# A change to a kernel

A Trainium2 kernel in raw Bass for eight cores. Each change is traced through the code before it is run; then its result is given, and at the end why.

## The inputs

From the reference program:

~~~python
D_MODEL = 1024
BATCH = 16
SEQ = 2048
DEPTH = 2
HEAD_DIM_A = 64
N_HEADS_A = 6
D_A = N_HEADS_A * HEAD_DIM_A
HEAD_DIM_B = 96
N_HEADS_B = 4
D_B = N_HEADS_B * HEAD_DIM_B
POOL_WINDOWS = (2, 4, 8, 16)
N_GROUPS_C = len(POOL_WINDOWS)
GROUP_DIM_C = 64
D_C = N_GROUPS_C * GROUP_DIM_C
D_MIX = D_A + D_B + D_C
D_IN = 2 * D_A + 2 * D_B + D_C
CONV_WIDTH = 31
CHUNK = 128
D_FF = ((8 * D_MODEL // 3 + 255) // 256) * 256
RMS_EPS = 1e-6
LN_EPS = 1e-5
kernel_name = "hybrid_conv_gmlp_pool_block"
def setup_inputs(seed: int = 0) -> dict:
    key = jax.random.key(seed)
    ks = jax.random.split(key, 20)
    n = lambda k, shape, s: jax.random.normal(k, shape, jnp.float32) * s
    L = DEPTH
    return {
        "x": n(ks[0], (BATCH, SEQ, D_MODEL), 1.0),
        "norm1_g": 1.0 + n(ks[1], (L, D_MODEL), 0.02),
        "w_in": n(ks[2], (L, D_MODEL, D_IN), D_MODEL ** -0.5),
        "conv_w": n(ks[3], (L, CONV_WIDTH, D_A), CONV_WIDTH ** -0.5),
        "conv_b": n(ks[4], (L, D_A), 0.01),
        "conv_ln_g": 1.0 + n(ks[5], (L, D_A), 0.02),
        "conv_ln_b": n(ks[6], (L, D_A), 0.01),
        "w_pw": n(ks[7], (L, D_A, D_A), D_A ** -0.5),
        "sg_ln_g": 1.0 + n(ks[8], (L, D_B), 0.02),
        "sg_ln_b": n(ks[9], (L, D_B), 0.01),
        "w_s": n(ks[10], (L, N_HEADS_B, CHUNK, CHUNK), CHUNK ** -0.5),
        "b_s": 1.0 + n(ks[11], (L, N_HEADS_B, CHUNK), 0.02),
        "w_pool": n(ks[12], (L, N_GROUPS_C, GROUP_DIM_C, GROUP_DIM_C), GROUP_DIM_C ** -0.5),
        "pool_scale": 1.0 + n(ks[13], (L, D_C), 0.02),
        "w_out": n(ks[14], (L, D_MIX, D_MODEL), D_MIX ** -0.5),
        "norm2_g": 1.0 + n(ks[15], (L, D_MODEL), 0.02),
        "w_gate_up": n(ks[16], (L, D_MODEL, 2 * D_FF), D_MODEL ** -0.5),
        "w_down": n(ks[17], (L, D_FF, D_MODEL), D_FF ** -0.5),
        "final_g": 1.0 + n(ks[18], (D_MODEL,), 0.02),
    }
~~~

## The kernel

This version passes the check below. Parts that the changes do not touch are left out, as marked.

~~~python
import numpy as np
import concourse.bass as bass
import concourse.mybir as mybir
from concourse.bass_utils import run_bass_kernel_spmd
F32 = mybir.dt.float32
BF16 = mybir.dt.bfloat16
AF = mybir.ActivationFunctionType
ALU = mybir.AluOpType
D = 1024
S = 2048
NT = 512
NJ = S // NT
NTC = S // 128
DA = 384
# ... lines 15 to 20 left out
CW = 31
ZH = 16
W = ZH + NT
NB = S // 32
NG = DA // 4
# ... lines 26 to 28 left out
CHUNKS = [(0, 6), (6, 6), (12, 6), (18, 4)]
LASTC = len(CHUNKS) - 1
# ... lines 31 to 38 stand in the diff
PIECES = [[(0, 64, 0), (64, 32, 0), (96, 32, 1)], [(0, 64, 1), (64, 64, 2)], [(0, 32, 2), (32, 32, 3), (64, 64, 3)]]
BSROWS = [(0, 0, 96, 0), (0, 96, 32, 1), (1, 0, 64, 1), (1, 64, 64, 2), (2, 0, 32, 2), (2, 32, 96, 3)]
class Count:
    def __init__(self, nc, name, values, step=1):
        self.sem = nc.alloc_semaphore(name)
        self.step = step
        self.n = 0
        self.known = bool(values.get("complete"))
        self.values = values.setdefault(name, {})
    def up(self, *event):
        self.n += self.step
        self.values[event] = self.n
        return self.sem
    def at(self, *event):
        return self.values[event] if self.known else self.values.get(event, self.step)
# ... lines 54 to 56 left out
        self.of = values.setdefault("bank_of", {})
# ... lines 58 to 66 left out
        self.of[group] = i
# ... lines 68 to 70 left out
        return i, self.counts[name].sem, self.counts[name].at("bank", *prev)
# ... lines 72 to 76 left out
def build_pass(nseq, L, values):
    nc = bass.Bass("TRN2", target_bir_lowering=False)
    def din(name, shape):
        return nc.dram_tensor(name, list(shape), F32, kind="ExternalInput").ap()
# ... lines 81 to 83 left out
    conv_w_d = din("conv_w", [L, CW, DA])
# ... lines 85 to 100 left out
    toe_d = nc.dram_tensor("toe_scratch", [L, 24, 128, 1024], BF16).ap()
# ... lines 102 to 104 left out
    def alloc(name, shape, dt, at=None):
        nbytes = int(np.prod(shape[1:])) * (4 if dt == F32 else 2)
        nbytes = (nbytes + 31) // 32 * 32
        c = cur if at is None else at
        off = c[0]
        c[0] += nbytes
        assert c[0] <= (top if at is None else at[1]), (name, c, top)
        return nc.alloc_sbuf_tensor_at(name, list(shape), dt, offset=off)
# ... lines 113 to 127 left out
    lna = alloc("lna", [128, 4, 10], F32)
# ... lines 129 to 131 left out
    rU = region(16384)
    rR = region(24800)
    rA = region(24576)
    rD = region(12288)
    rZ = region(8448)
    bT = alloc("bT", [128, 3, 128], F32)
    rT = region(6144)
    rC = region(6144)
    hT = alloc("hT", [128, NJ, 8, NT], BF16, rH())
# ... lines 141 to 144 left out
    pbuf = alloc("pbuf", [128, NB + 1, NG], BF16, c)
# ... lines 146 to 151 left out
    yst = [alloc("yst%d" % i, [128, 4, DA], BF16, cA) for i in range(2)]
    ctk = [alloc("ct0", [128, 4, DA], F32, c), alloc("ct1", [128, 4, DA], F32, rC())]
    wsT = alloc("wsT", [128, 4, 128], BF16, c)
    cbT = alloc("cbT", [128, NG], F32, c)
    act = alloc("act", [128, 6, S], BF16, rA())
    c = rD()
# ... lines 158 to 165 stand in the diff
    wpl = alloc("wpl", [128, 2, 128], BF16, c)
    wplT = alloc("wplT", [128, 2, 128], BF16, c)
    wd = alloc("wd", [128, 6, D], BF16, rD())
# ... lines 169 to 186 left out
    ck = [alloc("ck0", [128, 64, NG], BF16, rA()), alloc("ck1", [128, 64, NG], BF16, rH(16384))]
    ckG = alloc("ckG", [128, 64, NG], BF16, rG())
    c = rC()
    stgC = [alloc("stgC%d" % i, [128, 4, 2, 128], BF16, c) for i in range(3)]
# ... lines 191 to 201 stand in the diff
    dv_ = Count(nc, "dve", values)
    ac_ = Count(nc, "act", values)
    gp_ = Count(nc, "pool", values)
    counts = {"pe": pe_, "dve": dv_, "act": ac_, "pool": gp_}
# ... lines 206 to 209 left out
    d_wl = Count(nc, "dma_wl", values, 16 * 4)
    d_tw = [Count(nc, "dma_toewr%d" % i, values, 16) for i in range(2)]
# ... lines 212 to 215 left out
    d_ws = Count(nc, "dma_ws", values, 16)
    d_gf = Count(nc, "dma_gf", values, 16)
    d_wag = [Count(nc, "dma_wag%d" % i, values, 16) for i in range(2)]
    d_wuvz = [Count(nc, "dma_wuvz%d" % i, values, 16) for i in range(3)]
    d_wpw = Count(nc, "dma_wpw", values, 16)
    d_wpl = Count(nc, "dma_wpl", values, 16 * 4)
    d_wo = Count(nc, "dma_wo", values, 16 * 3)
    d_p = [Count(nc, "dma_p%d" % i, values, 16 * 16) for i in range(NJ)]
    d_ct = [Count(nc, "dma_ct%d" % i, values, 16 * 16) for i in range(NJ)]
    d_toe = [Count(nc, "dma_toe%d" % i, values, 16) for i in range(NTOE)]
    d_ring = [Count(nc, "dma_ring%d" % i, values, 32) for i in range(NRING)]
    d_wd = Count(nc, "dma_wd", values, 16)
# ... lines 228 to 236 left out
    def hb_of(tag, tc):
        return hb_edge[tc % 2] if edge(tag) else hb_main[tc % 4]
# ... lines 239 to 241 left out
    def edge(tag):
        return tag[0] == 1 and tag[2] == 0 and tag[1] > 0
    def hb_on_act(tag, tc):
        return tc % 2 == 1 if tag[0] == 1 else tc % 4 == 3
# ... lines 246 to 255 stand in the diff
            if sem is not None:
# ... lines 257 to 263 left out
        def norm_tr(tag, tc):
            i = group("T", tag, tc)
            if hb_on_act(tag, tc):
                e.wait_ge(ac_.sem, ac_.at("hb", tag, tc))
            else:
                e.wait_ge(gp_.sem, gp_.at("hb", tag, tc))
            for k in range(8):
                ins = e.transpose(bankb[i][:, k * 128:(k + 1) * 128], hb_of(tag, tc)[:, k * 128:(k + 1) * 128], identb[:])
            ins.then_inc(pe_.up("T", tag, tc), 1)
        def ag(s, l, tc):
            j, q = tc // 4, tc % 4
            e.wait_ge(dv_.sem, dv_.at("bank", "T", (1, s, l), tc))
# ... lines 276 to 309 left out
            e.wait_ge(ac_.sem, ac_.at("bank", "plT", s, l))
# ... lines 311 to 328 left out
        def conv(s, l, n):
            if n is None:
                return
            i = group("cv", s, l, n)
            if n == 0:
                for j in range(NJ):
                    e.wait_ge(d_p[j].sem, d_p[j].at(s, l))
                e.wait_ge(gp_.sem, gp_.at("pad", s, l))
            for half in range(2):
                sl = (2 * n + half) % NTOE
                e.wait_ge(d_toe[sl].sem, d_toe[sl].at(s, l, 2 * n + half))
# ... lines 340 to 390 left out
                    e.wait_ge(ac_.sem, ac_.at("bank", "wc", s, l, 1, 1))
# ... lines 392 to 395 left out
                        e.wait_ge(ac_.sem, ac_.at("bank", "YA", s, l, j, 2))
# ... lines 397 to 399 left out
        def gate_up(s, l, f, j):
# ... lines 401 to 405 left out
            if f == 0:
                e.wait_ge(dv_.sem, dv_.at("bank", "T", (2, s, l), 4 * j + 3))
            for t, nm in enumerate(("gate", "up")):
                i = group(nm, s, l, f, j)
                run(bank[i][:], [(ring[sl][:, t, k, fc], hT[:, j, k, :]) for k in range(8)]).then_inc(
                    pe_.up(nm, s, l, f, j), 1)
# ... lines 412 to 423 stand in the diff
                run(bank[i][:], [(act[:, fi, tok], wd[:, fi, h * 512:(h + 1) * 512]) for fi in range(nf)]).then_inc(
                    pe_.up("dn", s, l, ci, tc, h), 1)
        e.wait_ge(dv_.sem, dv_.at("band"))
        e.wait_ge(d_wl.sem, d_wl.at())
        for l in range(L):
            for n in range(13):
                i = group("ck", l, n)
                for idx in range(5 * n, min(5 * n + 5, 64)):
                    o = 63 - idx % 32 - 32 * (idx // 32)
                    for c4 in range(4):
                        ps = slice(32 * c4, 32 * c4 + 32)
                        ins = e.matmul(bank[i][ps, (idx - 5 * n) * NG:(idx - 5 * n + 1) * NG], band[ps, o:o + 32],
                                       wl4[ps, l, :], start=True, stop=True)
                ins.then_inc(pe_.up("ck", l, n), 1)
# ... lines 438 to 441 left out
            e.transpose(bank[i][:, 0:NPV], pvst[l][0:NPV, :], identF[0:NPV, 0:NPV]).then_inc(pe_.up("pv", l), 1)
# ... lines 443 to 449 stand in the diff
            for tc in range(NTC):
                ag(s, l, tc)
                if tc + lead < NTC:
                    norm_tr(t1, tc + lead)
# ... lines 454 to 470 left out
            nx = next_of(s, l)
            for ci, (f0, nf) in enumerate(CHUNKS):
                if ci < LASTC:
                    for f in range(f0, f0 + nf):
                        for j in range(NJ):
# ... lines 476 to 478 left out
                            if f == 0 and j == 1:
                                norm_tr(t2, 14)
                                norm_tr(t2, 15)
                    for tc in range(NTC):
                        down(s, l, ci, tc)
                else:
# ... lines 485 to 497 stand in the diff
            if tag == (1, 0, 0) and tc == 8:
                e.wait_ge(d_ck.sem, d_ck.at("out"))
            g = pv[:, tag[2], (PV_G1 if tag[0] == 1 else PV_G2):][:, 0:8]
            e.wait_ge(pe_.sem, pe_.at("T", tag, tc))
            e.tensor_tensor(out=hT[:, j, :, q * 128:(q + 1) * 128],
                            in0=bankb[BK("T", tag, tc)].rearrange("p (k t) -> p k t", t=128),
                            in1=g.unsqueeze(2).broadcast_to([128, 8, 128]), op=ALU.mult).then_inc(
                BK.free("dve", "T", tag, tc), 1)
# ... lines 506 to 511 left out
                    e.wait_ge(pe_.sem, pe_.at("dn", *prev_of(s, l), LASTC, NTC - 1, 1))
            e.wait_ge(ac_.sem, ac_.at("bank", "g", s, l, tc))
# ... lines 514 to 533 left out
            ln_stats(lnv, vg, lambda q: (ac_.sem, ac_.at("bank", "v", s, l, j, q)), ("lnv", s, l, j))
        def ln_a(s, l, j):
            e.wait_ge(d_ct[j].sem, d_ct[j].at(s, l))
            if j > 0:
                e.wait_ge(ac_.sem, ac_.at("cn", s, l, j - 1, 3))
            ln_stats(lna, ctk[j % 2], lambda q: (d_ct[j].sem, d_ct[j].at(s, l)), ("lna", s, l, j))
# ... lines 540 to 547 left out
            e.wait_ge(ac_.sem, ac_.at("bank", "u", s, l, j, 2))
            for c in range(3):
                e.wait_ge(dv_.sem, dv_.at("bank", "s", s, l, j, c))
# ... lines 551 to 568 left out
            e.wait_ge(ac_.sem, ac_.at("bank", "z", s, l, j, 1))
# ... lines 570 to 598 left out
        def add_x(tc, h, *grp):
            e.wait_ge(pe_.sem, pe_.at(*grp))
            xs = x[:, tc, h * 512:(h + 1) * 512]
            e.tensor_tensor(out=xs, in0=xs, in1=bank[BK(*grp)][:], op=ALU.add).then_inc(BK.free("dve", *grp), 1)
        def final(s, tc):
            tag = (3, s, 0)
            if tc >= 2:
                e.wait_ge(d_out[tc % 2].sem, d_out[tc % 2].at(s, tc - 2))
            if tc == 0:
                e.wait_ge(d_gf.sem, d_gf.at(s))
# ... lines 609 to 620 stand in the diff
            ps = slice(32 * c4, 32 * c4 + 32)
            e.tensor_copy(out=band[ps, 33:65], in_=identF[ps, 32 * c4:32 * c4 + 32]).then_inc(dv_.up("band"), 1)
        for l in range(L):
            for n in range(0, 13, 2):
                w = min(5, 64 - 5 * n)
                e.wait_ge(pe_.sem, pe_.at("ck", l, n))
                e.tensor_copy(out=ck[l][:, 5 * n:5 * n + w, :].rearrange("p i g -> p (i g)"),
                              in_=bank[BK("ck", l, n)][:, 0:w * NG]).then_inc(BK.free("dve", "ck", l, n), 1)
        def expand(r):
# ... lines 630 to 643 stand in the diff
        e.wait_ge(gp_.sem, gp_.at("iota"))
# ... lines 645 to 650 left out
        e.wait_ge(dv_.sem, dv_.at("bank", "pv", L - 1))
# ... lines 652 to 670 stand in the diff
                if j == NJ - 1:
                    ln_a(s, l, 0)
# ... lines 673 to 684 left out
                    conv_put(s, l, conv_at(s, l, j, "z", m))
# ... lines 686 to 700 stand in the diff
            n = 0
            for ci, (f0, nf) in enumerate(CHUNKS):
                order = [(f, j) for f in range(f0, f0 + nf) for j in range(NJ)]
                if ci == LASTC:
                    order = [(f, j) for j in range(NJ) for f in range(f0, f0 + nf)]
                for f, j in order:
                    e.wait_ge(ac_.sem, ac_.at("bank", "gate", s, l, f, j))
                    e.wait_ge(pe_.sem, pe_.at("up", s, l, f, j))
# ... lines 709 to 714 left out
                    if f == 0 and j == 1:
                        norm_put(t2, 14)
                        norm_put(t2, 15)
# ... lines 718 to 759 stand in the diff
                e.wait_ge(dv_.sem, dv_.at("bank", "a", s, l, tc - 2))
            elif tc == 0:
                if prev_of(s, l) is not None:
                    e.wait_ge(pe_.sem, pe_.at("dn", *prev_of(s, l), LASTC, NTC - 1, 1))
            e.activation(out=sg[tc % 2][:], in_=bank[BK("g", s, l, tc)][:, 0:DA], func=AF.Sigmoid).then_inc(
# ... lines 765 to 769 left out
        def prep_w(s, l):
# ... lines 771 to 775 left out
            for m in range(2):
                up = BK.free("act", "plT", s, l) if m == 1 else ac_.up("plTp", s, l)
                e.activation(out=wplT[:, m, :], in_=bankb[BK("plT", s, l)][:, m * 128:(m + 1) * 128], func=AF.Copy,
                             scale=pvc(l, PV_PS + m)).then_inc(up, 1)
        def fold_w(s, l):
            for h in range(2):
                hc = slice(h * 512, (h + 1) * 512)
                e.wait_ge(pe_.sem, pe_.at("wa", s, l, h, 2))
                for ic in range(3):
                    e.activation(out=w_out[:, ic, hc], in_=bank[BK("wa", s, l, h, ic)][:], func=AF.Copy).then_inc(
                        BK.free("act", "wa", s, l, h, ic), 1)
                for m in range(2):
                    e.wait_ge(pe_.sem, pe_.at("wc", s, l, h, m))
                    e.activation(out=w_out[:, 6 + m, hc], in_=bank[BK("wc", s, l, h, m)][:], func=AF.Copy).then_inc(
                        BK.free("act", "wc", s, l, h, m), 1)
        def uvz(s, l, j):
            if j > 0:
                e.wait_ge(ac_.sem, ac_.at("vn", s, l, j - 1, 3))
            for q in range(4):
                e.wait_ge(pe_.sem, pe_.at("v", s, l, j, q))
                e.activation(out=vg[:, q, :], in_=bank[BK("v", s, l, j, q)][:, 0:DB], func=AF.Gelu).then_inc(
                    BK.free("act", "v", s, l, j, q), 1)
            if j == NJ - 1:
                cn_apply(s, l, 0)
            if j > 0:
                e.wait_ge(dv_.sem, dv_.at("yc", s, l, j - 1))
                e.activation(out=zc[:, :, 0:ZH], in_=zc[:, :, NT:NT + ZH], func=AF.Copy).then_inc(
# ... lines 803 to 826 left out
        def cn_apply(s, l, j):
            e.wait_ge(gp_.sem, gp_.at("lna", s, l, j))
            if j >= 2:
                e.wait_ge(pe_.sem, pe_.at("YA", s, l, j - 2, 2))
            for q in range(4):
                e.activation(out=cn[j % 2][:, q, :], in_=ctk[j % 2][:, q, :], func=AF.Identity, scale=lna[:, q, 8:9],
                             bias=lna[:, q, 9:10]).then_inc(ac_.up("cn", s, l, j, q), 1)
        def ya_put(s, l, j):
            for c in range(3):
                e.wait_ge(pe_.sem, pe_.at("YA", s, l, j, c))
                e.activation(out=hT[:, j, c, :], in_=bankb[BK("YA", s, l, j, c)][:, 0:NT], func=AF.Silu,
                             scale=pvc(l, PV_LNG + c), bias=pvc(l, PV_LNB + c)).then_inc(
# ... lines 839 to 855 stand in the diff
# ... lines 856 to 858 left out
            for c4 in range(4):
                ps = slice(32 * c4, 32 * c4 + 32)
# ... lines 861 to 863 left out
        for l in range(L):
            for n in range(1, 13, 2):
                w = min(5, 64 - 5 * n)
                e.wait_ge(pe_.sem, pe_.at("ck", l, n))
                e.activation(out=ck[l][:, 5 * n:5 * n + w, :].rearrange("p i g -> p (i g)"),
                             in_=bank[BK("ck", l, n)][:, 0:w * NG], func=AF.Copy).then_inc(
                    BK.free("act", "ck", l, n), 1)
        for s, l in SL:
            t1 = (1, s, l)
# ... lines 873 to 898 stand in the diff
# ... lines 899 to 901 left out
# ... lines 902 to 907 stand in the diff
                e.wait_ge(dv_.sem, dv_.at("bank", "wo", s, l, tc, 1))
# ... lines 909 to 915 stand in the diff
            hb_act(t2, 15)
            nx = next_of(s, l)
            n = 0
            hist = []
            for ci, (f0, nf) in enumerate(CHUNKS):
# ... lines 921 to 923 left out
                for f, j in order:
                    e.wait_ge(pe_.sem, pe_.at("gate", s, l, f, j))
                    if n >= 2:
                        e.wait_ge(dv_.sem, dv_.at("bank", "up", s, l, *hist[n - 2]))
# ... lines 928 to 931 left out
                    if l + 1 < L and s == 0 and 4 <= n - 1 < 28:
# ... lines 933 to 952 stand in the diff
            e.wait_ge(ac_.sem, ac_.at("sq", tag, tc))
            e.tensor_scalar(out=rsd[:, kind, tc:tc + 1], in0=ssq[:, kind, tc:tc + 1], scalar1=RMS_EPS, scalar2=None,
                            op0=ALU.add).then_inc(gp_.up("ms", tag, tc), 1)
            e.wait_ge(gp_.sem, gp_.at("ms", tag, tc))
            e.tensor_tensor(out=rsd[:, kind, tc:tc + 1], in0=rsd[:, kind, tc:tc + 1], in1=mhalf[:, 0:1],
                            op=ALU.pow).then_inc(gp_.up("rstd", tag, tc), 1)
        def ln_scale(name, buf, s, l, j):
            e.wait_ge(dv_.sem, dv_.at("st", name, s, l, j))
            e.tensor_tensor(out=buf[:, :, 8:9], in0=buf[:, :, 8:9], in1=mhalf[:].unsqueeze(2),
                            op=ALU.pow).then_inc(gp_.up("lr", name, s, l, j), 1)
            e.wait_ge(gp_.sem, gp_.at("lr", name, s, l, j))
            e.tensor_tensor(out=buf[:, :, 9:10], in0=buf[:, :, 9:10], in1=buf[:, :, 8:9],
                            op=ALU.mult).then_inc(gp_.up(name, s, l, j), 1)
        def hb_scale(tag, tc):
            rstd(tag, tc)
# ... lines 968 to 973 stand in the diff
            wv = w_in_d[l].rearrange("(k p) c -> p k c", p=128)
            for h in range(2):
                e.dma_start(out=w_ag[:, :, h * DA:(h + 1) * DA], in_=wv[:, :, h * DA:(h + 1) * DA]).then_inc(
                    d_wag[h].up(s, l), 16)
        def load_win_uvz(s, l):
            wv = w_in_d[l].rearrange("(k p) c -> p k c", p=128)
            for b, (c0, c1) in enumerate(((384, 768), (768, 1024), (0, 384))):
                e.dma_start(out=w_uvz[:, :, c0:c1], in_=wv[:, :, 768 + c0:768 + c1]).then_inc(d_wuvz[b].up(s, l), 16)
        def load_ws(s, l):
            e.dma_start(out=wsst[:], in_=w_s_d[l].rearrange("h t s -> t h s")).then_inc(d_ws.up(s, l), 16)
        def load_pw(s, l):
# ... lines 985 to 988 left out
            for g in range(4):
# ... lines 990 to 995 stand in the diff
# ... lines 996 to 1005 left out
        def load_wd(s, l, ci):
            f0, nf = CHUNKS[ci]
# ... lines 1008 to 1019 stand in the diff
        e.affine_select(out=identF[:], in_=onesF[:], pattern=[[-1, 128]], compare_op=ALU.is_equal, fill=0.0, base=0,
# ... lines 1021 to 1027 stand in the diff
            e.iota(invc[:, m, :], [[1, ZH]], base=1, channel_multiplier=0,
                   allow_small_or_imprecise_dtypes=True).then_inc(gp_.up("iota"), 1)
        e.wait_ge(gp_.sem, gp_.at("mhalf"))
        for s, l in SL:
            t1 = (1, s, l)
            pr = prev_of(s, l)
            if pr is None:
                for tc in range(0, 4, 2):
                    rstd(t1, tc)
                    rstd(t1, tc + 1)
                    e.wait_ge(gp_.sem, gp_.at("rstd", t1, tc))
                    e.tensor_scalar(out=hb_of(t1, tc)[:], in0=x[:, tc, :], scalar1=rsd[:, 1, tc:tc + 1], scalar2=None,
# ... lines 1040 to 1055 stand in the diff
                e.wait_ge(pe_.sem, pe_.at("dn", *pr, LASTC, NTC - 1, 1))
                e.memset(pbuf[:, 0, :], 0.0).then_inc(gp_.up("pad", s, l), 1)
# ... lines 1058 to 1064 stand in the diff
                    for i in range(3):
                        e.wait_ge(d_tw1[i].sem, d_tw1[i].at(21 + i))
                load_pw(s, l)
            e.wait_ge(ac_.sem, ac_.at("bank", "ws", s, l))
            if l == 0 and s > 0:
                for i in range(2):
                    e.wait_ge(d_out[i].sem, d_out[i].at(s - 1, NTC - 2 + i))
# ... lines 1072 to 1093 stand in the diff
                e.wait_ge(d_ct[3].sem, d_ct[3].at(s, l))
                load_win_uvz(*nx)
                if l + 1 < L and s == 0:
                    e.wait_ge(ac_.sem, ac_.at("cn", s, l, NJ - 1, 3))
# ... lines 1098 to 1102 left out
            for ci, (f0, nf) in enumerate(CHUNKS):
                if ci < LASTC:
                    for fp in range(f0 // 2, (f0 + nf) // 2):
                        if fp + NRING < NFP:
                            e.wait_ge(pe_.sem, pe_.at("up", s, l, 2 * fp + 1, NJ - 1))
                            load_ring(s, l, fp + NRING)
                    e.wait_ge(pe_.sem, pe_.at("dn", s, l, ci, NTC - 1, 1))
                    load_wd(s, l, ci + 1)
                    if ci == 0 and l + 1 < L and s == 0:
                        e.wait_ge(ac_.sem, ac_.at("xp1", 23, 3))
                        load_win_ag(*nx)
            if l + 1 < L:
# ... lines 1115 to 1126 stand in the diff
        def toe_load(s, l, n):
# ... lines 1128 to 1134 left out
            e.dma_start(out=toe[sl][:].rearrange("p g s t -> p (g s t)"), in_=toe_d[l, n]).then_inc(
# ... lines 1136 to 1147 stand in the diff
            if j == 1:
                e.wait_ge(ac_.sem, ac_.at("bank", "wc", s, l, 1, 1))
            if j >= 2:
                e.wait_ge(ac_.sem, ac_.at("cn", s, l, j - 2, 3))
            d_ct[j].up(s, l)
            for b in range(4):
                for c4 in range(4):
                    i0 = 16 * (j % 2) + b
                    e.dma_start(out=ctk[j % 2][32 * b:32 * b + 32, :, c4 * NG:(c4 + 1) * NG],
                                in_=cst[j // 2][32 * c4:32 * c4 + 32, i0:i0 + 13:4, :]).then_inc(d_ct[j].sem, 16)
        def par_load(l):
# ... lines 1159 to 1161 left out
                    (sg_ln_b_d[l], PV_SGB, 3)]
# ... lines 1163 to 1174 stand in the diff
            par_load(l)
        for tc in range(4, 8):
            x_load(0, tc)
# ... lines 1178 to 1190 stand in the diff
                e.wait_ge(pe_.sem, pe_.at("dn", *pr, LASTC, NTC - 1, 1))
# ... lines 1192 to 1195 left out
            for c4 in range(4):
                e.dma_start(out=cbT[32 * c4:32 * c4 + 32, :],
                            in_=conv_b_d[l, c4 * NG:(c4 + 1) * NG].partition_broadcast(32)).then_inc(d_cb.sem, 16)
            y_move(s, l, 0)
            y_move(s, l, 1)
# ... lines 1201 to 1206 stand in the diff
            for n in range(NTOE, 24):
                toe_load(s, l, n)
            for j in range(NJ):
# ... lines 1210 to 1237 left out
    values = {}
# ... lines 1239 to 1263 left out
~~~

## The check

Each version is built for the chip and then run in the instruction-level simulator with its race detector on. The run must end, and the outputs must be finite and agree with the reference within bounds. A version can fail by a data race, a semaphore race, a deadlock, NaN or inf, wrong values, a read of memory that it has not written, or a refusal by the build. The simulator fills memory that was never written with NaN and refuses most reads of bytes that still belong to an earlier tile.

## Change 1, to the kernel above

~~~diff
--- before.py
+++ after.py
@@ -31,8 +31,8 @@
 NRING = 3
 NTOE = 3
 NCV = NG // 8
-CONV_AT = [(0, "z", 0), (0, "z", 1), (0, "u", 0), (0, "u", 1), (0, "u", 2), (1, "v", 1), (1, "v", 3), (1, "z", 0),
-           (1, "z", 1), (1, "u", 0), (1, "u", 1), (1, "u", 2)]
+CONV_AT = [(0, "u", 0), (0, "u", 1), (0, "u", 2), (1, "v", 1), (1, "v", 3), (1, "z", 0), (1, "z", 1), (1, "u", 0),
+           (1, "u", 1), (1, "u", 2), (2, "v", 1), (2, "v", 3)]
 CONV_AT_FIRST = [(1, "v", 1), (1, "v", 3), (1, "z", 0), (1, "z", 1), (1, "u", 0), (1, "u", 1), (1, "u", 2), (2, "v", 1),
                  (2, "v", 3), (2, "z", 0), (2, "z", 1), (2, "u", 0)]
 PV_G1, PV_G2, PV_LNG, PV_LNB, PV_PS, PV_SGG, PV_SGB, NPV = 0, 8, 16, 19, 22, 24, 27, 30
@@ -158,8 +158,9 @@
     vg = alloc("vg", [128, 4, DB], F32, c)
     vn = alloc("vn", [128, 4, DB], BF16, c)
     ug = alloc("ug", [128, 3, NT], BF16, c)
-    sg = [alloc("sg%d" % i, [128, DA], F32, rD(9216 + 1536 * i)) for i in range(2)]
-    wsst = alloc("wsst", [128, 4, 128], BF16, rD())
+    sg = [alloc("sg%d" % i, [128, DA], F32, rT(1536 * i)) for i in range(2)]
+    junk = alloc("junk", [128, D], BF16, rD(1024))
+    wsst = alloc("wsst", [128, 4, 128], BF16, rT(3072))
     c = rC()
     wpw = alloc("wpw", [128, 3, DA], BF16, c)
     wpwT = alloc("wpwT", [128, 3, DA], BF16, c)
@@ -191,11 +192,12 @@
     c = rA(12288)
     band = alloc("band", [128, 96], BF16, c)
     wl4 = alloc("wl4", [128, L, NG], BF16, c)
-    stg = [alloc("stg0", [128, 24, 2, 128], BF16, rU()), alloc("stg1", [128, 24, 2, 128], BF16, rR(12512))]
+    stg = [alloc("stg0", [128, 24, 2, 128], BF16, rD()), alloc("stg1", [128, 24, 2, 128], BF16, rR(12512))]
     c = rC()
     onesF = alloc("onesF", [128, 128], F32, c)
     identF = alloc("identF", [128, 128], F32, c)
     pvst = [alloc("pvst%d" % i, [32, 128], F32, c) for i in range(L)]
+    wlF = alloc("wlF", [128, L, NG], F32, c)
     bank = [nc.alloc_psum_tensor("bank%d" % i, [128, 512], F32) for i in range(8)]
     bankb = [b[:].bitcast(BF16) for b in bank]
     pe_ = Count(nc, "pe", values)
@@ -246,10 +248,18 @@
     def conv_at(s, l, j, kind, i):
         table = CONV_AT_FIRST if s == 0 and l == 0 else CONV_AT
         return table.index((j, kind, i)) if (j, kind, i) in table else None
+    def lead_of(s, l):
+        return 4 if s == 0 and l == 0 else 10 if l > 0 else 5
     def late_fold(s, l):
         return s == 0 and l == 0
     def pvc(l, i):
         return pv[:, l, i:i + 1]
+    def y_pieces(e, s, l, j, parts):
+        for b in parts:
+            for c4 in range(4):
+                i0 = 1 + 16 * j + b
+                e.dma_start(out=pbuf[32 * c4:32 * c4 + 32, i0:i0 + 13:4, :],
+                            in_=yst[j % 2][32 * b:32 * b + 32, :, c4 * NG:(c4 + 1) * NG]).then_inc(d_p[j].sem, 16)
     def tensor_engine(e):
         def group(*name):
             i, sem, v = BK.take(*name)
@@ -412,12 +422,9 @@
         def down(s, l, ci, tc):
             f0, nf = CHUNKS[ci]
             tok = slice(tc * 128, (tc + 1) * 128)
-            if ci < LASTC:
-                if tc == 0:
-                    e.wait_ge(d_wd.sem, d_wd.at(s, l, ci))
-                    e.wait_ge(dv_.sem, dv_.at("bank", "up", s, l, f0 + nf - 1, NJ - 1))
-            elif tc % 4 == 0:
+            if tc == 0:
                 e.wait_ge(d_wd.sem, d_wd.at(s, l, ci))
+            if tc % 4 == 0:
                 e.wait_ge(dv_.sem, dv_.at("bank", "up", s, l, f0 + nf - 1, tc // 4))
             for h in range(2):
                 i = group("dn", s, l, ci, tc, h)
@@ -443,7 +450,7 @@
         for s, l in SL:
             t1 = (1, s, l)
             first = s == 0 and l == 0
-            lead = 4 if first else 12 if l > 0 else 6
+            lead = lead_of(s, l)
             if first:
                 for tc in range(4):
                     norm_tr(t1, tc)
@@ -485,13 +492,13 @@
                     for j in range(NJ):
                         for f in range(f0, f0 + nf):
                             gate_up(s, l, f, j)
-                            if nx is not None:
-                                slot = 4 * j + f - f0
-                                lag = 4 if nx[1] > 0 else 10
-                                if slot >= lag:
-                                    norm_tr((1,) + nx, slot - lag)
-                        for q in range(4):
-                            down(s, l, ci, 4 * j + q)
+                            slot = 4 * j + f - f0
+                            if slot >= 4:
+                                down(s, l, ci, slot - 4)
+                            if nx is not None and slot >= 16 - lead_of(*nx):
+                                norm_tr((1,) + nx, slot - 16 + lead_of(*nx))
+                    for q in range(4):
+                        down(s, l, ci, 12 + q)
     def vector_engine(e):
         def norm_put(tag, tc):
             j, q = tc // 4, tc % 4
@@ -609,12 +616,14 @@
             e.wait_ge(gp_.sem, gp_.at("rstd", tag, tc))
             e.scalar_tensor_tensor(out=ost[tc % 2][:], in0=x[:, tc, :], scalar=rsd[:, 0, tc:tc + 1], in1=gFB[:],
                                    op0=ALU.mult, op1=ALU.mult).then_inc(dv_.up("fin", s, tc), 1)
-        for i in range(2):
-            e.memset(stg[i][:].rearrange("p g s t -> p (g s t)").bitcast(F32), 0.0).then_inc(dv_.up("stg0", i), 1)
+        e.memset(wlF[:], 0.0).then_inc(dv_.up("wl0"), 1)
+        e.memset(stg[0][:].rearrange("p g s t -> p (g s t)").bitcast(F32), 0.0).then_inc(dv_.up("stg0"), 1)
         e.memset(mcol[0:64, :], 0.0).then_inc(dv_.up("mcol0"), 1)
         e.memset(mcol[64:128, :], 1.0).then_inc(dv_.up("mcol1"), 1)
         for m, p0, w in ((0, 0, 2.0), (0, 64, 4.0), (1, 0, 8.0), (1, 64, 16.0)):
             e.memset(wcol[p0:p0 + 64, m:m + 1], w).then_inc(dv_.up("wcol", m, p0), 1)
+        e.wait_ge(d_wl.sem, d_wl.at())
+        e.tensor_copy(out=wl4[:], in_=wlF[:]).then_inc(dv_.up("wl4"), 1)
         e.wait_ge(gp_.sem, gp_.at("identF"))
         e.wait_ge(gp_.sem, gp_.at("band0"))
         for c4 in range(4):
@@ -630,14 +639,17 @@
             if r == 0:
                 e.wait_ge(dv_.sem, dv_.at("bank", "ck", 0, 12))
                 e.wait_ge(ac_.sem, ac_.at("bank", "ck", 0, 11))
+            elif r == 1:
+                e.wait_ge(gp_.sem, gp_.at("stg1"))
             elif r >= 2:
                 e.wait_ge(d_tw[r % 2].sem, d_tw[r % 2].at(r - 2))
-            for c4 in range(2):
+            for c4 in range(3):
                 ps = slice(32 * c4, 32 * c4 + 32)
                 e.tensor_copy(out=stg[r % 2][ps, :, :, 32 * c4:32 * c4 + 32],
                               in_=ck[0][ps, :, 24 * r:24 * r + 24].rearrange("p (s t) g -> p g s t", t=32)).then_inc(
                     dv_.up("xp", r, c4), 1)
         expand(0)
+        expand(1)
         for l in range(L):
             e.wait_ge(pe_.sem, pe_.at("pv", l))
             e.tensor_copy(out=pv[:, l, 0:NPV], in_=bank[BK("pv", l)][:, 0:NPV]).then_inc(BK.free("dve", "pv", l), 1)
@@ -652,19 +664,18 @@
         for s, l in SL:
             t1 = (1, s, l)
             first = s == 0 and l == 0
-            lead = 4 if first else 12 if l > 0 else 6
+            lead = lead_of(s, l)
             if first:
                 for tc in range(4):
                     norm_put(t1, tc)
-                expand(1)
             for tc in range(NTC):
                 glu(s, l, tc)
-                if l == 0 and s > 0 and tc < 3:
-                    final(s - 1, 13 + tc)
+                if l == 0 and s > 0 and tc < 4:
+                    final(s - 1, 12 + tc)
                 if tc + lead < NTC:
                     norm_put(t1, tc + lead)
-                if first and tc in (1, 3):
-                    expand(2 + tc // 2)
+                if first and tc in (9, 11):
+                    expand(2 if tc == 9 else 3)
             for j in range(NJ):
                 for q in range(4):
                     conv_put(s, l, conv_at(s, l, j, "v", q))
@@ -686,15 +697,16 @@
                 pool_sums(s, l, j)
                 for c in range(3):
                     conv_put(s, l, conv_at(s, l, j, "u", c))
+                if j == NJ - 1:
+                    ln_a(s, l, 1)
                 pool_finals(s, l, j)
             gate_b(s, l, NJ - 1)
-            ln_a(s, l, 1)
             t2 = (2, s, l)
             for tc in range(NTC):
                 for h in range(2):
                     add_x(tc, h, "wo", s, l, tc, h)
-                if tc % 4 == 0 and 4 <= tc < 12:
-                    ln_a(s, l, tc // 4 + 1)
+                if tc in (2, 6):
+                    ln_a(s, l, tc // 4 + 2)
                 if tc >= 3:
                     norm_put(t2, tc - 3)
             nx = next_of(s, l)
@@ -718,42 +730,52 @@
                     if ci == LASTC:
                         fi = f - f0
                         slot = 4 * j + fi
-                        if l + 1 == L and slot >= 4:
-                            final(s, slot - 4)
-                        lag = 4 if l + 1 < L else 10
-                        if nx is not None and slot >= lag:
-                            norm_put((1,) + nx, slot - lag)
-                        if fi == nf - 1:
-                            for q in range(4):
-                                tc = 4 * j + q
-                                for h in range(2):
-                                    add_x(tc, h, "dn", s, l, ci, tc, h)
-                                if nx is None and tc >= 13:
-                                    final(s, tc - 1)
+                        if slot >= 4:
+                            for h in range(2):
+                                add_x(slot - 4, h, "dn", s, l, ci, slot - 4, h)
+                        if l + 1 == L and slot >= 5:
+                            final(s, slot - 5)
+                        if nx is not None and slot >= 16 - lead_of(*nx):
+                            norm_put((1,) + nx, slot - 16 + lead_of(*nx))
+                if ci == LASTC:
+                    for tc in range(12, NTC):
+                        for h in range(2):
+                            add_x(tc, h, "dn", s, l, ci, tc, h)
+                        if l + 1 == L and (tc == 12 or nx is None):
+                            final(s, tc - 1)
                 if ci < LASTC:
                     for tc in range(NTC):
                         for h in range(2):
                             add_x(tc, h, "dn", s, l, ci, tc, h)
-            if l + 1 == L:
-                final(s, 15 if nx is None else 12)
+            if nx is None:
+                final(s, 15)
     def scalar_engine(e):
         def square(tag, tc):
             kind = tag[0] % 3
             if tag[0] == 3:
-                junk = hT[:, tc // 4, 2 * (tc % 4):2 * (tc % 4) + 2, :].rearrange("p k t -> p (k t)")
+                rest = hT[:, tc // 4, 2 * (tc % 4):2 * (tc % 4) + 2, :].rearrange("p k t -> p (k t)")
+            elif edge(tag) and tc >= 7:
+                rest = junk[:]
+                if tc > 7:
+                    e.wait_ge(ac_.sem, ac_.at("sq", tag, tc - 1))
             else:
-                junk = hb_of(tag, tc)[:]
+                rest = hb_of(tag, tc)[:]
                 if hb_prev(tag, tc) is not None:
                     e.wait_ge(pe_.sem, pe_.at("T", tag, hb_prev(tag, tc)))
-            e.activation(out=junk, in_=x[:, tc, :], func=AF.Square, scale=1.0 / 32.0,
+            e.activation(out=rest, in_=x[:, tc, :], func=AF.Square, scale=1.0 / 32.0,
                          accum_out=ssq[:, kind, tc:tc + 1]).then_inc(ac_.up("sq", tag, tc), 1)
         def sq_first(s, tc):
             e.wait_ge(d_x[tc].sem, d_x[tc].at(s))
             square((1, s, 0), tc)
         def hb_act(tag, tc):
             e.wait_ge(gp_.sem, gp_.at("rstd", tag, tc))
+            if edge(tag) and tc >= 7:
+                e.wait_ge(pe_.sem, pe_.at("T", tag, tc - 2))
             e.activation(out=hb_of(tag, tc)[:], in_=x[:, tc, :], func=AF.Copy,
                          scale=rsd[:, tag[0], tc:tc + 1]).then_inc(ac_.up("hb", tag, tc), 1)
+        def last_square(s, l, tc):
+            e.wait_ge(dv_.sem, dv_.at("bank", "dn", s, l, LASTC, tc, 1))
+            square((1, s, l + 1) if l + 1 < L else (3, s, 0), tc)
         def sig(s, l, tc):
             e.wait_ge(pe_.sem, pe_.at("g", s, l, tc))
             if tc >= 2:
@@ -839,17 +861,22 @@
                     BK.free("act", "YA", s, l, j, c), 1)
         def expand(r):
             if r == 0:
-                for i in range(2):
-                    e.wait_ge(dv_.sem, dv_.at("stg0", i))
+                e.wait_ge(dv_.sem, dv_.at("stg0"))
                 e.wait_ge(dv_.sem, dv_.at("bank", "ck", 0, 12))
                 e.wait_ge(ac_.sem, ac_.at("bank", "ck", 0, 11))
+            elif r == 1:
+                e.wait_ge(gp_.sem, gp_.at("stg1"))
             elif r >= 2:
                 e.wait_ge(d_tw[r % 2].sem, d_tw[r % 2].at(r - 2))
-            for c4 in range(2, 4):
-                ps = slice(32 * c4, 32 * c4 + 32)
-                e.activation(out=stg[r % 2][ps, :, :, 32 * c4:32 * c4 + 32],
-                             in_=ck[0][ps, :, 24 * r:24 * r + 24].rearrange("p (s t) g -> p g s t", t=32),
-                             func=AF.Copy).then_inc(ac_.up("xp", r, c4), 1)
+            e.activation(out=stg[r % 2][96:128, :, :, 96:128],
+                         in_=ck[0][96:128, :, 24 * r:24 * r + 24].rearrange("p (s t) g -> p g s t", t=32),
+                         func=AF.Copy).then_inc(ac_.up("xp", r), 1)
+        def toe_write(r):
+            e.wait_ge(dv_.sem, dv_.at("xp", r, 2))
+            e.wait_ge(ac_.sem, ac_.at("xp", r))
+            e.dma_start(out=toe_d[0, 6 * r:6 * r + 6].rearrange("n p c -> p n c"),
+                        in_=stg[r % 2][:].rearrange("p (n g) s t -> p n (g s t)", g=4)).then_inc(
+                d_tw[r % 2].up(r), 16)
         def expand_later(n):
             if n == 0:
                 e.wait_ge(d_ck.sem, d_ck.at("in"))
@@ -873,26 +900,30 @@
             first = s == 0 and l == 0
             if first:
                 expand(0)
+                expand(1)
                 for tc in range(4):
                     sq_first(s, tc)
                 hb_act(t1, 1)
+                toe_write(0)
                 hb_act(t1, 3)
-                expand(1)
+                toe_write(1)
                 sq_first(s, 4)
                 sq_first(s, 5)
                 hb_act(t1, 5)
-            elif l > 0:
-                hb_act(t1, 15)
             for tc in range(NTC):
                 sig(s, l, tc)
+                if l > 0 and tc == 0:
+                    hb_act(t1, 15)
                 if l == 0:
-                    nt = tc + (6 if first else 8)
+                    nt = tc + (6 if first else 7)
                     if nt < NTC:
                         sq_first(s, nt)
                         if hb_on_act(t1, nt):
                             hb_act(t1, nt)
-                if first and tc in (1, 3):
-                    expand(2 + tc // 2)
+                if first and tc in (9, 11):
+                    expand(2 if tc == 9 else 3)
+                if first and tc in (10, 12):
+                    toe_write(2 if tc == 10 else 3)
                 if tc == 14:
                     prep_s(s, l)
                     if not late_fold(s, l):
@@ -902,6 +933,7 @@
             for j in range(NJ):
                 uvz(s, l, j)
             ya_put(s, l, 0)
+            cn_apply(s, l, 1)
             t2 = (2, s, l)
             e.wait_ge(dv_.sem, dv_.at("yc", s, l, NJ - 1))
             for tc in range(NTC):
@@ -909,7 +941,7 @@
                 square(t2, tc)
                 if tc > 0 and hb_on_act(t2, tc - 1):
                     hb_act(t2, tc - 1)
-                if tc % 4 == 1 and tc + 4 < NTC:
+                if tc in (4, 8):
                     cn_apply(s, l, tc // 4 + 1)
                 if tc % 4 == 2 and tc + 2 < NTC:
                     ya_put(s, l, tc // 4 + 1)
@@ -933,20 +965,20 @@
                         expand_later(n - 5)
                     if ci == LASTC:
                         slot = 4 * j + f - f0
-                        if l + 1 < L:
-                            if f == f0 and j > 0:
-                                hb_act((1,) + nx, 4 * j - 1)
-                        elif nx is not None and slot >= 8:
-                            sq_first(s + 1, slot - 8)
-                            if hb_on_act((1,) + nx, slot - 8):
-                                hb_act((1,) + nx, slot - 8)
-                        if f - f0 == nf - 1:
-                            for q in range(4):
-                                tc = 4 * j + q
-                                e.wait_ge(dv_.sem, dv_.at("bank", "dn", s, l, ci, tc, 1))
-                                square((1,) + nx if l + 1 < L else (3, s, 0), tc)
-                            if l + 1 < L:
-                                hb_act((1,) + nx, 4 * j + 1)
+                        if slot >= 4:
+                            last_square(s, l, slot - 4)
+                        if l + 1 < L and slot >= 5 and hb_on_act((1,) + nx, slot - 5):
+                            hb_act((1,) + nx, slot - 5)
+                        if l + 1 == L and nx is not None and slot >= 9:
+                            sq_first(s + 1, slot - 9)
+                            if hb_on_act((1,) + nx, slot - 9):
+                                hb_act((1,) + nx, slot - 9)
+            for tc in range(12, NTC):
+                last_square(s, l, tc)
+                if l + 1 < L and tc < 15 and hb_on_act((1,) + nx, tc - 1):
+                    hb_act((1,) + nx, tc - 1)
+            if l + 1 < L:
+                hb_act((1,) + nx, 13)
     def gpsimd_engine(e):
         def rstd(tag, tc):
             kind = tag[0] % 3
@@ -968,6 +1000,8 @@
             if hb_on_act(tag, tc):
                 return
             e.wait_ge(gp_.sem, gp_.at("rstd", tag, tc))
+            if edge(tag) and tc >= 7:
+                e.wait_ge(pe_.sem, pe_.at("T", tag, tc - 2))
             e.tensor_scalar(out=hb_of(tag, tc)[:], in0=x[:, tc, :], scalar1=rsd[:, tag[0], tc:tc + 1], scalar2=None,
                             op0=ALU.mult).then_inc(gp_.up("hb", tag, tc), 1)
         def load_win_ag(s, l):
@@ -990,6 +1024,10 @@
                 m, h = g // 2, g % 2
                 e.dma_start(out=wpl[64 * h:64 * h + 64, m, 64 * h:64 * h + 64], in_=w_pool_d[l, g]).then_inc(
                     d_wpl.sem, 16)
+        def y_half(s, l):
+            e.wait_ge(dv_.sem, dv_.at("bank", "a", s, l, NTC - 1))
+            d_p[3].up(s, l)
+            y_pieces(e, s, l, NJ - 1, (2, 3))
         def load_wout(s, l):
             d_wo.up(s, l)
             for k0, k1 in ((0, 3), (6, 8), (3, 6)):
@@ -1008,12 +1046,7 @@
             e.dma_start(out=wd[:, 0:nf, :],
                         in_=w_down_d[l, f0 * 128:(f0 + nf) * 128, :].rearrange("(f p) n -> p f n", p=128)).then_inc(
                 d_wd.up(s, l, ci), 16)
-        e.memset(wl4[:], 0.0).then_inc(gp_.up("wl0"), 1)
-        e.wait_ge(gp_.sem, gp_.at("wl0"))
-        d_wl.up()
-        for c4 in range(4):
-            e.dma_start(out=wl4[32 * c4:32 * c4 + CW, :, :],
-                        in_=conv_w_d[:, :, c4 * NG:(c4 + 1) * NG].rearrange("l k g -> k l g")).then_inc(d_wl.sem, 16)
+        load_win_ag(0, 0)
         e.memset(onesF[:], 1.0).then_inc(gp_.up("onesF"), 1)
         e.memset(band[:], 0.0).then_inc(gp_.up("band0"), 1)
         e.wait_ge(gp_.sem, gp_.at("band0"))
@@ -1021,7 +1054,7 @@
                         channel_multiplier=1).then_inc(gp_.up("identF"), 1)
         e.wait_ge(gp_.sem, gp_.at("identF"))
         e.tensor_copy(out=identb[:], in_=identF[:]).then_inc(gp_.up("identb"), 1)
-        load_win_ag(0, 0)
+        e.memset(stg[1][:].rearrange("p g s t -> p (g s t)").bitcast(F32), 0.0).then_inc(gp_.up("stg1"), 1)
         e.memset(mhalf[:], -0.5).then_inc(gp_.up("mhalf"), 1)
         e.memset(onesb[:], 1.0).then_inc(gp_.up("onesb"), 1)
         for m in range(2):
@@ -1040,16 +1073,13 @@
                                     op0=ALU.mult).then_inc(gp_.up("hb", t1, tc), 1)
                 load_ws(s, l)
                 e.memset(pbuf[:, 0, :], 0.0).then_inc(gp_.up("pad", s, l), 1)
-                for tc in range(4, 10):
+                for tc in range(4, 9):
                     hb_scale(t1, tc)
-                for tc in range(10, 14):
+                load_win_uvz(s, l)
+                for tc in range(9, NTC):
                     hb_scale(t1, tc)
-                e.wait_ge(d_tw[0].sem, d_tw[0].at(2))
-                load_win_uvz(s, l)
-                for tc in range(14, NTC):
-                    hb_scale(t1, tc)
-                e.wait_ge(dv_.sem, dv_.at("xp", 3, 1))
-                e.wait_ge(ac_.sem, ac_.at("xp", 3, 3))
+                e.wait_ge(dv_.sem, dv_.at("xp", 3, 2))
+                e.wait_ge(ac_.sem, ac_.at("xp", 3))
                 load_wout(s, l)
                 load_pw(s, l)
             else:
@@ -1058,7 +1088,7 @@
                 load_ws(s, l)
                 load_wout(s, l)
                 if l == 0:
-                    for tc in range(8, NTC):
+                    for tc in range(7, NTC):
                         hb_scale(t1, tc)
                     e.wait_ge(pe_.sem, pe_.at("T", t1, NTC - 1))
                 elif s == 0:
@@ -1072,22 +1102,23 @@
             e.memset(zc[:, :, 0:ZH], 0.0).then_inc(gp_.up("zhalo", s, l), 1)
             e.affine_select(out=wsT[:], in_=wsT[:], pattern=[[0, 4], [1, 128]], compare_op=ALU.is_ge, fill=0.0, base=0,
                             channel_multiplier=-1).then_inc(gp_.up("wsT", s, l), 1)
+            y_half(s, l)
             for j in range(3):
                 ln_scale("lnv", lnv, s, l, j)
             ln_scale("lna", lna, s, l, 0)
             ln_scale("lnv", lnv, s, l, 3)
+            ln_scale("lna", lna, s, l, 1)
             e.wait_ge(d_ct[0].sem, d_ct[0].at(s, l))
             e.wait_ge(d_ct[1].sem, d_ct[1].at(s, l))
             for fp in range(NRING):
                 load_ring(s, l, fp)
             e.wait_ge(dv_.sem, dv_.at("yb", s, l, NJ - 1, 2))
             load_wd(s, l, 0)
-            ln_scale("lna", lna, s, l, 1)
             t2 = (2, s, l)
             for tc in range(NTC):
-                if tc in (5, 9):
-                    ln_scale("lna", lna, s, l, tc // 4 + 1)
                 hb_scale(t2, tc)
+                if tc in (2, 6):
+                    ln_scale("lna", lna, s, l, tc // 4 + 2)
             nx = next_of(s, l)
             if nx is not None:
                 e.wait_ge(d_ct[2].sem, d_ct[2].at(s, l))
@@ -1115,12 +1146,10 @@
                 for tc in range(NTC):
                     hb_scale((1,) + nx, tc)
             else:
-                for j in range(NJ):
-                    if nx is not None and j >= 2:
-                        for q in range(4):
-                            hb_scale((1,) + nx, 4 * (j - 2) + q)
-                    for q in range(4):
-                        rstd((3, s, 0), 4 * j + q)
+                for slot in range(4, 20):
+                    rstd((3, s, 0), slot - 4)
+                    if nx is not None and 9 <= slot < 16:
+                        hb_scale((1,) + nx, slot - 9)
     def sync_engine(e):
         def x_load(s, tc):
             e.dma_start(out=x[:, tc, :], in_=x_d[s, tc * 128:(tc + 1) * 128, :]).then_inc(d_x[tc].up(s), 16)
@@ -1136,12 +1165,11 @@
                 d_toe[sl].up(s, l, n), 16)
         def y_move(s, l, j):
             e.wait_ge(dv_.sem, dv_.at("bank", "a", s, l, 4 * j + 3))
-            d_p[j].up(s, l)
-            for b in range(4):
-                for c4 in range(4):
-                    i0 = 1 + 16 * j + b
-                    e.dma_start(out=pbuf[32 * c4:32 * c4 + 32, i0:i0 + 13:4, :],
-                                in_=yst[j % 2][32 * b:32 * b + 32, :, c4 * NG:(c4 + 1) * NG]).then_inc(d_p[j].sem, 16)
+            if j < NJ - 1:
+                d_p[j].up(s, l)
+                y_pieces(e, s, l, j, (0, 1, 2, 3))
+            else:
+                y_pieces(e, s, l, j, (0, 1))
         def c_move(s, l, j):
             if j == 0:
                 e.wait_ge(dv_.sem, dv_.at("bank", "cv", s, l, NCV - 1))
@@ -1163,12 +1191,11 @@
             for src, r0, nr in srcs:
                 e.dma_start(out=pvst[l][r0:r0 + nr, :], in_=src.rearrange("(r c) -> r c", c=128)).then_inc(
                     d_par[l].sem, 16)
-        def toe_write(r):
-            e.wait_ge(dv_.sem, dv_.at("xp", r, 1))
-            e.wait_ge(ac_.sem, ac_.at("xp", r, 3))
-            e.dma_start(out=toe_d[0, 6 * r:6 * r + 6].rearrange("n p c -> p n c"),
-                        in_=stg[r % 2][:].rearrange("p (n g) s t -> p n (g s t)", g=4)).then_inc(
-                d_tw[r % 2].up(r), 16)
+        e.wait_ge(dv_.sem, dv_.at("wl0"))
+        d_wl.up()
+        for c4 in range(4):
+            e.dma_start(out=wlF[32 * c4:32 * c4 + CW, :, :],
+                        in_=conv_w_d[:, :, c4 * NG:(c4 + 1) * NG].rearrange("l k g -> k l g")).then_inc(d_wl.sem, 16)
         for tc in range(4):
             x_load(0, tc)
         for l in range(L):
@@ -1178,13 +1205,8 @@
         e.wait_ge(dv_.sem, dv_.at("bank", "ck", 1, 12))
         e.wait_ge(ac_.sem, ac_.at("bank", "ck", 1, 11))
         e.dma_start(out=ck_d[1], in_=ck[1][:].rearrange("p i g -> p (i g)")).then_inc(d_ck.up("out"), 16)
-        for tc in range(8, 12):
+        for tc in range(8, NTC):
             x_load(0, tc)
-        toe_write(0)
-        for tc in range(12, NTC):
-            x_load(0, tc)
-        for r in range(1, 4):
-            toe_write(r)
         for s, l in SL:
             pr = prev_of(s, l)
             if pr is not None:
@@ -1201,6 +1223,7 @@
             y_move(s, l, 2)
             if l == 0 and s > 0:
                 e.wait_ge(pe_.sem, pe_.at("T", (1, s, l), NTC - 1))
+            e.wait_ge(dv_.sem, dv_.at("bank", "a", s, l, NTC - 1))
             for n in range(NTOE):
                 toe_load(s, l, n)
             y_move(s, l, 3)
~~~

### Trace

Step 1. Inventory in diff order.
- CONV_AT entries shift later.
- `sg` and `wsst` move from rD to rT. `junk` is new at rD bytes 1024–3071. `stg0` moves from rU to rD. `wlF` is new in rC.
- `lead_of` and `y_pieces` are new.
- `down` waits per `tc % 4`, and the last chunk is interleaved by slot on PE, DVE, ACT and Pool.
- DVE: `wlF` memset and cast, expand over three quadrants, new places for `final`, `ln_a` and `expand`.
- ACT: `square` uses `junk` for edge tags, `hb_act` gains a T wait, `toe_write` moves here, `last_square` is new.
- Pool: `stg1` memset, `y_half`, and the wait `d_tw[0].at(2)` is removed before `load_win_uvz`.
- Sync: conv_w loads, split `y_move`, a wait on `a(NTC-1)` before `toe_load`, `toe_write` removed.

Step 2. Space. `stg0` is 24·2·128·2 = 12288 bytes, exactly `region(12288)`. rT holds `sg` at 0–3071 and `wsst` at 3072–4095, of 6144. rC holds 512+512+2·512+768 = 2816 of 6144. Everything fits.

Step 3. Does `junk` overwrite `wd` while the last chunk still reads it? `wd` rows 0 and 1 cover bytes 0–4095. But `edge(tag)` needs `tag[1] > 0` and `tag[2] == 0`, and inside the last chunk `sq_first(s + 1, slot - 9)` reaches only tc 6. Square 7 runs at AG tc 0, after `sig`, which waits on `pe_.at("dn", *prev_of(s, l), LASTC, NTC - 1, 1)`. That wait closes it. Repeated writes of `junk` are ordered by `ac_.at("sq", tag, tc - 1)`.

Step 4. Are edge hb buffers overwritten before the transpose? There are two buffers. For tc ≥ 7 the writer waits on T(tc−2); for smaller tc the square waits on T of `hb_prev`. Transpose 0 comes at PE slot 11 and square 2 at ACT slot 11, after hb 0 was made from the slot 9 square. No cycle appears.

Step 5. Interleaved last chunk and hT. Tag-3 squares write `hT[:, tc // 4, …]`. At slot 4 the square goes to block 0, after `dn` tc 0 is freed; PE issued that matmul after the j = 0 gate_ups, and matmuls complete in order. With lead 10, norm_put 0 at slot 6 writes block 0, norm_put 4 at slot 10 block 1, norm_put 8 at slot 14 block 2, each after that block's four gate_up slots. Closed.

Step 6. `hb_act` count for `l + 1 < L`. Slots 5–15 give tc 1, 3, 5, 7, 9. The tail loop gives 11 at tc 12 and 13 at tc 14, since `tc < 15` admits 14. Then `hb_act((1,) + nx, 13)` runs again. So `hb_main[1]` is written twice by ACT with the same values. The second write waits only on `rstd` 13, and `last_square(15)` between them waits on DVE and on an earlier T; neither proves the first write complete. The reader waits on the later recorded count, so the value is right. Two writes of one buffer stand with no semaphore between them. ACT is strict FIFO, so the harm depends on how the detector treats one engine's own queue.

Step 7. conv_w load. The DVE memset of `wlF` raises `wl0`, sync waits on it, four DMAs add 64, and DVE waits on `d_wl` before `tensor_copy(out=wl4[:]…)`. PE waits on `band`, a later DVE count. The rows the DMA does not fill hold zeros. Closed.

Step 8. First expands. r = 0 waits on the DVE count of `ck` 12, later than the `stg0` memset; r = 1 waits on Pool's `stg1`. `toe_write` waits on `xp r 2` of DVE and `xp r` of ACT, so all four quadrants are ready. Expand 2 waits on `d_tw[0].at(0)` and expand 3 on `d_tw[1].at(1)`. Those reuses are ordered.

Step 9. What else lives where `stg0` now is? rD starts with `vg`, [128,4,384] fp32, bytes 0–6143, then `vn` and `ug`, to 12288. `stg0` covers all of them on 128 partitions. Its last reader is `toe_write(2)`, issued from ACT at AG tc 10 of (0,0): it reads all of `stg[0]` by DMA and raises `d_tw[0]` to 32 (r = 0 gave 16). Who waits for that value before `vg` is written?

Step 10. The writer is `uvz(0,0,0)`: `j > 0` is false, so its first acts are `e.wait_ge(pe_.sem, pe_.at("v", s, l, j, q))` and the Gelu into `vg[:, 0, :]`. It does not wait on `d_tw`. ACT's printed code between tc 10 and `uvz` holds expand 3 (which waits on `d_tw[1]`), `toe_write(3)` (which waits on xp counts), `sig` and `prep_s`. Issuing the DMA from ACT does not order its completion: the Trainium skill's DMA page says the ordering a kernel author has is the completion semaphore.

Step 11. Can the order arrive indirectly? The removed Pool wait `e.wait_ge(d_tw[0].sem, d_tw[0].at(2))` stood ahead of `load_win_uvz`, whose data the v matmuls need; it would have carried the order through d_wuvz and PE to ACT. Now `load_win_uvz(s, l)` follows `hb_scale` of tc 8 with no such wait. Pool's later waits on `xp` 3 concern the fills of `stg1`. The remaining natural waiter is sync's `toe_load`, whose inner lines are left out. Even if it waited for every toe write, PE meets `d_toe` only in `conv`, and `CONV_AT_FIRST` begins at `(1, "v", 1)`, after j = 0's v groups. So the j = 0 writes of `vg` get no order from there. The left-out ACT lines 899–901 and the PE lines of v are unchanged, and the old layout kept `stg0` outside rD. They cannot be checked here.

Step 12. Remaining places. `y_half` and `y_move(3)` issue 8 DMAs each on `d_p[3]`, 256 in all, equal to the step, and PE waits for the total. Toe slots apparently share rT with `sg` and `wsst`; the new wait on `a(NTC-1)` follows `sig(15)`, hence `prep_s` at tc 14. The allocation lines of toe are left out.

Step 13. Weighing. The earliest fault is the toe write of r = 2 reading rD while ACT writes `vg` in the first layer, with no semaphore between them on any schedule. The doubled `hb_act` 13 comes later and is weaker. In time the DMA would probably finish first and the values survive, but the race detector should report the pair. The forecast is a data race.

Verdict before the run: it fails with a data race (chance of passing: 13 in 100).

### Result

The version failed with a data race.

~~~text
RaceCondition: Single-core race (core 0)
WRITE(vg_73) without proper synchronization with prior op READ(stg0_112) that updates dma_toewr0 to 32, but this WRITE only waited on dma_toewr0 >= 16. The prior op is SDMA packets on HWDGE queue of Activation (qActDynamicHW) engines 0,1,2,3,4,5,6,7,8,9,10,11,12,13,14,15 (#2 on engine 0).
Prior Instruction I-21986 : ACT DMACopy out=[dt.bfloat16@toe_scratch_set+1572864:[[1024, 128], [131072, 6], [1, 1024]]] in=[dt.bfloat16@stg0_112_set:[[6144, 128], [1024, 6], [1, 1024]]] queue=qActDynamicHW mode=Copy oob_is_err=True cce_op=AluOpType.bypass single_packet=False ant_dge_precooked=True  update:S[dma_toewr0]+=16
Current Instruction I-22010 : ACT Activation out=[dt.float32@vg_73_set:[[1536, 128], [1, 384]]] in=[dt.float32@bank5_set:[[512, 128], [1, 384]], 0, 1, 0] func=ActivationFunctionType.Gelu  update:S[act]++1
~~~

## Trying a fix

Steps 9 and 10 found this: I-21986 is `toe_write(2)` reading `stg0` and raising `dma_toewr0` to 32; I-22010 is the first Gelu into `vg`, covered only to 16. ACT must wait for 32 there. Step 6's repeated `hb_act` 13 also lacks ordering, so it goes.

~~~diff
--- before.py
+++ after.py
@@ -812,4 +812,6 @@
                         BK.free("act", "wc", s, l, h, m), 1)
         def uvz(s, l, j):
+            if s == 0 and l == 0 and j == 0:
+                e.wait_ge(d_tw[0].sem, d_tw[0].at(2))
             if j > 0:
                 e.wait_ge(ac_.sem, ac_.at("vn", s, l, j - 1, 3))
@@ -978,6 +980,4 @@
                 if l + 1 < L and tc < 15 and hb_on_act((1,) + nx, tc - 1):
                     hb_act((1,) + nx, tc - 1)
-            if l + 1 < L:
-                hb_act((1,) + nx, 13)
     def gpsimd_engine(e):
         def rstd(tag, tc):
~~~

The full count of 32 proves the read of `stg0` complete before ACT writes `vg`, and then `vn` and `ug`. ACT issued that DMA earlier in its own stream, so the wait cannot deadlock. Restoring Pool's old wait before `load_win_uvz` would withhold `hb` 9 onward and block the AG tokens that `toe_write(2)` follows. The tail loop still makes `hb` 13 once. Hidden overlaps in left-out allocations, chiefly of `toe` and rT, remain the main risk. Chance of passing: 66 in 100.

The patched version stopped with an error in the simulator.

~~~text
RuntimeError: Attempt to update semaphore #146 dma_p3 but it's being used by a software dma
~~~

### A second try, on top of the first

The race on `vg` is not reported again; another fault that it hid now shows. The simulator refuses an update of `dma_p3` because a software DMA uses it. Change 1 made Pool's `y_half` issue pieces 2 and 3 of the last y block on `d_p[3]`, a software DMA, while `y_move` issues pieces 0 and 1 from the sync queue on the same semaphore. Step 12 added them, 8 and 8 DMAs, to 256, but that sum does not make the sharing legal. Each kind needs its own semaphore: 8 times 16, 128 a layer, on `d_p[3]`, and 128 on a new one, with `conv` on PE waiting for both before it reads `pbuf`. Moving Pool's half back to sync would also cure it, but would drop the split. No other printed count mixes the two kinds.

~~~diff
--- before.py
+++ after.py
@@ -223,5 +223,6 @@
     d_wpl = Count(nc, "dma_wpl", values, 16 * 4)
     d_wo = Count(nc, "dma_wo", values, 16 * 3)
-    d_p = [Count(nc, "dma_p%d" % i, values, 16 * 16) for i in range(NJ)]
+    d_p = [Count(nc, "dma_p%d" % i, values, 16 * (16 if i < NJ - 1 else 8)) for i in range(NJ)]
+    d_ph = Count(nc, "dma_ph", values, 16 * 8)
     d_ct = [Count(nc, "dma_ct%d" % i, values, 16 * 16) for i in range(NJ)]
     d_toe = [Count(nc, "dma_toe%d" % i, values, 16) for i in range(NTOE)]
@@ -255,10 +256,10 @@
     def pvc(l, i):
         return pv[:, l, i:i + 1]
-    def y_pieces(e, s, l, j, parts):
+    def y_pieces(e, s, l, j, parts, sem):
         for b in parts:
             for c4 in range(4):
                 i0 = 1 + 16 * j + b
                 e.dma_start(out=pbuf[32 * c4:32 * c4 + 32, i0:i0 + 13:4, :],
-                            in_=yst[j % 2][32 * b:32 * b + 32, :, c4 * NG:(c4 + 1) * NG]).then_inc(d_p[j].sem, 16)
+                            in_=yst[j % 2][32 * b:32 * b + 32, :, c4 * NG:(c4 + 1) * NG]).then_inc(sem, 16)
     def tensor_engine(e):
         def group(*name):
@@ -344,4 +345,5 @@
                 for j in range(NJ):
                     e.wait_ge(d_p[j].sem, d_p[j].at(s, l))
+                e.wait_ge(d_ph.sem, d_ph.at(s, l))
                 e.wait_ge(gp_.sem, gp_.at("pad", s, l))
             for half in range(2):
@@ -1027,6 +1029,6 @@
         def y_half(s, l):
             e.wait_ge(dv_.sem, dv_.at("bank", "a", s, l, NTC - 1))
-            d_p[3].up(s, l)
-            y_pieces(e, s, l, NJ - 1, (2, 3))
+            d_ph.up(s, l)
+            y_pieces(e, s, l, NJ - 1, (2, 3), d_ph.sem)
         def load_wout(s, l):
             d_wo.up(s, l)
@@ -1166,9 +1168,6 @@
         def y_move(s, l, j):
             e.wait_ge(dv_.sem, dv_.at("bank", "a", s, l, 4 * j + 3))
-            if j < NJ - 1:
-                d_p[j].up(s, l)
-                y_pieces(e, s, l, j, (0, 1, 2, 3))
-            else:
-                y_pieces(e, s, l, j, (0, 1))
+            d_p[j].up(s, l)
+            y_pieces(e, s, l, j, (0, 1, 2, 3) if j < NJ - 1 else (0, 1), d_p[j].sem)
         def c_move(s, l, j):
             if j == 0:
~~~

Each semaphore now serves one kind of DMA, and each layer adds 128 to both, matching the recorded steps. PE waits for both before the first conv, so `pbuf` is complete, and the next layer's writes of `yst` follow PE. A left-out line that waits only on `d_p[3]` before reusing `yst` would miss Pool's half. Beyond that, overlaps of rT and the reordered last chunk have not been run to the end, so a further hidden fault is possible. Chance of passing: 62 in 100.

The patched version passed the check.

The run confirms the two repairs together: ACT waits for 32 before writing `vg`, and each half of the last y block counts on its own semaphore. The patched version was not run on a chip. It cures both faults and keeps the split, at the price of one more semaphore, one more PE wait and one ACT wait. Deleting the second `hb_act((1,) + nx, 13)` was not tested alone, so no run proves it necessary. That later uses of `yst` follow PE is likely but cannot be read from the print, since the lines that rewrite it are left out.

## Why change 1 failed

The rule for the first fault is on the Trainium skill's DMA page: a DMA's data is ordered by the full count of its completion semaphore. Before the change `stg0` lay outside rD, and Pool waited for that count ahead of `load_win_uvz`. A chip has the same unordered pair, so a late DMA could send Gelu values into the Toeplitz scratch. How often that would happen is not run.

The rule for the second fault comes from the simulator's refusal: a semaphore that a software DMA uses may not also be updated by another kind of DMA. DMAs issued from Pool are software DMAs, and those from sync are hardware ones. Before the change `y_move` on sync issued all 16 DMAs of the last y block, so `d_p[3]` saw one kind. With the split, two semaphores are needed and `conv` must wait for both. What a chip would do with a shared one was not run.

The trace in hindsight. The forecast of a data race was right, and steps 9 to 11 decided it. Steps 11 and 12 rested in part on left-out lines: the matmul's wait on `d_wuvz`, other possible `d_toe` waits, and where the toe slots lie. The message settles the doubt of step 11, since ACT had waited only for 16.

The trace missed the second fault. Step 12 counted the DMAs of `y_half` and `y_move(3)` correctly to 256, but did not ask whether Pool and sync may share `d_p[3]`. The first try's forecast missed it too and looked for the risk in allocations.

Step 6's second `hb_act((1,) + nx, 13)` is really there: `tc == 14` already issues 13. The patched version deletes it, but whether the checker would object to it is not run.

To carry over. When a staging buffer is moved onto another region, find the last DMA that reads it and check that the first writer of each new neighbour waits for that DMA's full completion count; a wait deleted in the same change may have been the one that carried it. When part of a transfer moves to Pool, give that part its own semaphore and make the reader wait for both.
